# A change to a kernel

A Trainium2 kernel in Tile for eight cores. Each change is traced through the code before it is run; then its result is given, and at the end why.

## The inputs

From the reference program:

~~~python
D_MODEL = 1024
BATCH = 1
SEQ = 1024
DEPTH = 1
CHUNK = 64
Q_BLOCK = 128
SB_HEAD_DIM = 64
SB_HEADS = D_MODEL // 128
SB_WIDTH = SB_HEADS * SB_HEAD_DIM
SSM_WIDTH = D_MODEL // 2
SSM_GROUP = 16
SSM_GROUPS = SSM_WIDTH // SSM_GROUP
SSM_STATE = 64
N_MEM = 256
XA_HEADS = 4
XA_HEAD_DIM = D_MODEL // XA_HEADS
D_FF = 11 * D_MODEL // 4
CONV_WIDTH = 3
RMS_EPS = 1e-6
IN_WIDTH = 3 * SB_WIDTH + SSM_WIDTH + 2 * D_MODEL
kernel_name = "hybrid_stickbreak_s5_memxattn_convffn"
_drawn_inputs = setup_float32
def setup_float32(seed: int = 0) -> dict:
    key = jax.random.key(0)
    ks = jax.random.split(key, 32)
    L, D, G, P, C = DEPTH, D_MODEL, SSM_GROUPS, SSM_STATE, SSM_GROUP
    gain = lambda k: 1.0 + _normal(k, (L, D), 0.05)
    return {
        "x": _normal(ks[0], (BATCH, SEQ, D), 1.0),
        "mem": _normal(ks[1], (BATCH, N_MEM, D), 1.0),
        "norm_mix_pre": gain(ks[2]),
        "norm_mix_post": gain(ks[3]),
        "w_in": _normal(ks[4], (L, D, IN_WIDTH), D ** -0.5),
        "b_gate": _normal(ks[5], (L, 2 * D), 0.01),
        "ssm_a_re": -0.5 + _normal(ks[6], (L, G, P), 0.01),
        "ssm_a_im": jnp.pi * jnp.arange(P, dtype=jnp.float32)[None, None, :] + _normal(ks[7], (L, G, P), 0.01),
        "ssm_log_dt": jax.random.uniform(ks[8], (L, G), jnp.float32, math.log(1e-3), math.log(1e-1)),
        "ssm_b_re": _normal(ks[9], (L, G, P, C), (2 * C) ** -0.5),
        "ssm_b_im": _normal(ks[10], (L, G, P, C), (2 * C) ** -0.5),
        "ssm_c_re": _normal(ks[11], (L, G, C, P), (2 * P) ** -0.5),
        "ssm_c_im": _normal(ks[12], (L, G, C, P), (2 * P) ** -0.5),
        "ssm_d": _normal(ks[13], (L, SSM_WIDTH), 1.0),
        "ssm_w_glu": _normal(ks[14], (L, SSM_WIDTH, SSM_WIDTH), SSM_WIDTH ** -0.5),
        "ssm_b_glu": _normal(ks[15], (L, SSM_WIDTH), 0.01),
        "w_branch_attn": _normal(ks[16], (L, SB_WIDTH, D), SB_WIDTH ** -0.5),
        "w_branch_ssm": _normal(ks[17], (L, SSM_WIDTH, D), SSM_WIDTH ** -0.5),
        "w_out": _normal(ks[18], (L, D, D), D ** -0.5),
        "norm_xa_pre": gain(ks[19]),
        "norm_xa_post": gain(ks[20]),
        "norm_mem": gain(ks[21]),
        "xa_wq": _normal(ks[22], (L, D, D), D ** -0.5),
        "xa_wk": _normal(ks[23], (L, D, D), D ** -0.5),
        "xa_wv": _normal(ks[24], (L, D, D), D ** -0.5),
        "xa_wo": _normal(ks[25], (L, D, D), D ** -0.5),
        "norm_ffn_pre": gain(ks[26]),
        "norm_ffn_post": gain(ks[27]),
        "ffn_w_up": _normal(ks[28], (L, D, 2 * D_FF), D ** -0.5),
        "ffn_conv_w": _normal(ks[29], (L, CONV_WIDTH, 2 * D_FF), CONV_WIDTH ** -0.5),
        "ffn_conv_b": _normal(ks[30], (L, 2 * D_FF), 0.01),
        "ffn_w_down": _normal(ks[31], (L, D_FF, D), D_FF ** -0.5),
    }
def setup_float32(seed=0):
    import zlib
    import numpy as np
    out = dict(_drawn_inputs(seed))
    spreads = {}
    factors = {'b_gate': 8.0,
     'ssm_a_re': 64.0,
     'ssm_b_re': 3.708,
     'ssm_b_im': 3.676,
     'ssm_c_re': 3.647,
     'ssm_c_im': 3.682,
     'ssm_b_glu': 33.472,
     'ffn_conv_b': 7.978}
    for name, (base, spread) in spreads.items():
        noise = np.random.default_rng([zlib.crc32(name.encode()), seed]).standard_normal(out[name].shape)
        drawn = base * np.exp(spread * noise) if base else spread * noise
        out[name] = __import__('jax').numpy.asarray(drawn.astype(out[name].dtype))
    for name, factor in factors.items():
        out[name] = (out[name] * factor).astype(out[name].dtype)
    return out
def setup_inputs():
    return {k: jnp.asarray(v).astype(jnp.bfloat16) for k, v in setup_float32(0).items()}
~~~

## The kernel

This version passes the check below. Parts that the changes do not touch are left out, as marked.

~~~python
import numpy as np
import ml_dtypes
from concourse import mybir
import concourse.bass as bass
AF = mybir.ActivationFunctionType
OP = mybir.AluOpType
BF = mybir.dt.bfloat16
F32 = mybir.dt.float32
AX = mybir.AxisListType
G8 = [list(range(8))]
EPS = 1e-6
MAGIC = 12582912.0
TWO_PI = 6.2831845
NT = 50 + 258
# ... lines 15 to 33 left out
def _bf16_consts():
    ident = np.eye(128, dtype=np.float32)
    kk = np.arange(128)[:, None]
    cc = np.arange(128)[None, :]
# ... lines 38 to 40 left out
    return np.concatenate([ident, negtri, negones, mask], axis=1).astype(ml_dtypes.bfloat16)
def _f32_consts():
    top = (np.arange(128) < 64)[:, None]
    offs = [(0.0, -0.25), (0.25, 0.0), (0.5, 0.25), (0.25, 0.5), (0.5, 0.75), (0.75, 0.0)]
    expo = np.zeros((128, 50), np.float32)
    off = np.zeros((128, 50), np.float32)
    for i, (a, b) in enumerate(offs):
        e = np.arange(7, -1, -1) if i < 3 else np.arange(1, 9)
        expo[:, i * 8:i * 8 + 8] = e[None, :]
        off[:, i * 8:i * 8 + 8] = np.where(top, a, b)
# ... lines 51 to 65 stand in the diff
    with tc.sbuf_pool(name="S", bufs=1) as S, tc.psum_pool(name="P", bufs=1) as P:
        def T(zone, name, shape, dt=BF, at=None):
            n = 1
            for s in shape[1:]:
                n *= s
            n *= 4 if dt == F32 else 2
            n = (n + 31) // 32 * 32
            if at is None:
                at = zones[zone][0]
                zones[zone][0] += n
                assert zones[zone][0] <= zones[zone][1], (zone, name, zones[zone])
            return S.tile(list(shape), dt, name=name, offset=at)
        def MM(name="mm", shape=(128, 512), dt=F32):
            return P.tile(list(shape), dt, name=name, tag="mm", bufs=4)
# ... lines 80 to 86 stand in the diff
            with tc.collective(replica_groups=G8, shared_outs=[dst[:]], sems=1) as cc:
                (r_,) = cc.sems
                if rearrange is not None:
                    n = cc.remote_dma_broadcast_einops(kw.pop("dview", dst[:]), src, remote_sem=r_, rearrange=rearrange, **kw)
                else:
                    n = cc.remote_dma_broadcast_einops(kw.pop("dview", dst[:]), src, remote_sem=r_, repeat=repeat)
                cc.wait_inc(r_, n, acquire=[dst[:]])
# ... lines 94 to 107 stand in the diff
        x2 = T("misc", "x2", [128, 1024])
        gB = [T("misc", f"gB{i}", [128, 1024]) for i in range(3)]
        gates = T("misc", "gates", [128, 8, 2, 128])
        yall = T("misc", "yall", [128, 4, 128])
        oall = T("misc", "oall", [128, 4, 128])
# ... lines 113 to 121 left out
        wdn = T("w", "wdn", [128, 3, 1024], at=wup0)
        wup = T("w", "wup", [128, 8, 704], at=wup0 + 6144)
# ... lines 124 to 128 left out
        junk2 = T("mn", "junk2", [128, 1024])
        cf = T("mn", "cf", [128, nC])
        ph = T("mn", "ph", [128, 4, NT], F32)
        mag = T("mn", "mag", [128, 4, 50], F32)
# ... lines 133 to 145 stand in the diff
        wk = T("work", "wk", [128, 8, 256])
        wv = T("work", "wv", [128, 8, 256])
        wo = T("work", "wo", [128, 2, 1024])
        kT = T("work", "kTv", [128, 4, 128])
        def rowsrc(ap):
            return ap.rearrange("(r c) -> r c", c=128)
        w_in = ins["w_in"][0].rearrange("(k p) n -> p k n", p=128)
# ... lines 153 to 175 stand in the diff
        SP.dma_start(out=memt[:], in_=ins["mem"][0])
# ... lines 177 to 188 stand in the diff
            src = ins[nm][0].rearrange("(r k a) n -> k r a n", r=8, k=4)
            for kt in range(4):
                SP.dma_start(out=w_[:, kt, :], in_=src[kt])
        for h in range(2):
            SP.dma_start(out=xown[64 * h:64 * h + 64, :], in_=ins["x"][0, bass.ds(pid * 64 + 512 * h, 64), :])
        SP.dma_start(out=wout[:], in_=ins["w_out"][0].rearrange("(k p) n -> p k n", p=128))
        for i, nm in enumerate(("norm_mix_post", "norm_xa_post", "norm_ffn_post")):
            SP.dma_start(out=gB[i][:], in_=ins[nm][0:1, :].to_broadcast([128, 1024]))
        cws = ins["ffn_conv_w"][0]
# ... lines 198 to 202 left out
        def rstd(dst, src, eps=EPS):
            V.tensor_scalar(src, src, 1.0 / 1024, eps, OP.mult, OP.add)
            GP.tensor_tensor(dst, src, negh[:, 0:1], OP.pow)
        with tc.manual_schedule(engines={mybir.EngineType.Activation}):
# ... lines 207 to 211 left out
            dt, lr, fr, f8, r8, tm, den, wre, wim, t2, cre1, cim1 = [small[:, 4 * i:4 * i + 4] for i in range(12)]
            A.activation(dt, dtl[:], AF.Exp)
            V.tensor_tensor(lr, are, dt, OP.mult)
            V.tensor_tensor(fr, aim, dt, OP.mult)
            V.tensor_scalar(fr, fr, 1.0 / (2 * np.pi), None, OP.mult)
            V.tensor_scalar(tm, fr, MAGIC, -MAGIC, OP.add, OP.add)
            V.tensor_tensor(fr, fr, tm, OP.subtract)
# ... lines 219 to 232 stand in the diff
            tx = T("work", "tx", [128, 4, 50], F32)
            def xnorm(i):
                xi = xin[:, i, :]
                if i % 2 == 0:
                    A.activation(junk[:], xi, AF.Square, accum_out=ss[:, i:i + 1])
                else:
                    V.tensor_tensor_reduce(junk2[:], xi, xi, 1.0, 0.0, OP.mult, OP.add, ss[:, i:i + 1])
                rstd(rs[:, i:i + 1], ss[:, i:i + 1])
                V.tensor_scalar(xi, xi, rs[:, i:i + 1], None, OP.mult)
            def xtrans(g):
                for kp in range(4):
                    tp = TP()
                    tpv = tp[:].rearrange("p (b t) -> p b t", b=2)
                    for b in range(2):
                        for i in range(4):
                            PE.transpose(tpv[:, b, i * 128:(i + 1) * 128],
                                         xin[:, 4 * g + i, (2 * kp + b) * 128:(2 * kp + b + 1) * 128], ident)
                    for b in range(2):
                        k = 2 * kp + b
                        dst = hT[:, k, g * 512:(g + 1) * 512]
                        if b == 0:
                            A.activation(dst, tpv[:, b, :], AF.Copy, scale=g_mix[:, k:k + 1])
                        else:
# ... lines 256 to 271 stand in the diff
            KT = T("work", "KT", [128, 1024])
            vsb = T("work", "vsb", [128, 8, 128])
            GP.memset(QT[64:128, :], 0.0)
            GP.memset(KT[64:128, :], 0.0)
            GP.memset(vsb[:, :, 64:128], 0.0)
            for g in range(2):
                ps = MM("qk")
                for k in range(8):
                    mm(ps[:], wi[:, k, 0:2, :], hT[:, k, g * 512:(g + 1) * 512], k == 0, k == 7)
# ... lines 281 to 287 left out
            bw = T("work", "bw", [128, 2, 4, 16], F32)
            ta = T("work", "ta", [128, 512], F32)
            tb = T("work", "tb", [128, 512], F32)
# ... lines 291 to 293 left out
            V.tensor_tensor(t2, aim, aim, OP.mult)
            V.tensor_tensor(den, den, t2, OP.add)
            V.reciprocal(den, den)
            V.tensor_tensor(wre, cre1, are, OP.mult)
            V.tensor_tensor(t2, cim1, aim, OP.mult)
            V.tensor_tensor(wre, wre, t2, OP.add)
            V.tensor_tensor(wre, wre, den, OP.mult)
            V.tensor_tensor(wim, cim1, are, OP.mult)
# ... lines 302 to 307 stand in the diff
            V.tensor_tensor(bw[:, 0], braw[:, 0], wreb, OP.mult)
            V.tensor_tensor(tav, braw[:, 1], wimb, OP.mult)
            V.tensor_tensor(bw[:, 0], bw[:, 0], tav, OP.subtract)
            V.tensor_tensor(bw[:, 1], braw[:, 1], wreb, OP.mult)
            V.tensor_tensor(tav, braw[:, 0], wimb, OP.mult)
            V.tensor_tensor(bw[:, 1], bw[:, 1], tav, OP.add)
            blp = T("work", "blp", [128, 4, 15, 16])
            bl2 = T("work", "bl2", [128, 4, 8, 16])
            GP.memset(blp[:, :, 8:15, :], 0.0)
            ct = T("work", "ct", [128, 2, 4, 16], F32)
            cr = T("work", "cr", [128, 4, 16])
            g1 = T("work", "g1", [128, 4, 8, 16])
            g2 = T("work", "g2", [128, 4, 8, 16])
            ga = T("work", "ga", [128, 512], F32)
            gb_ = T("work", "gb_", [128, 512], F32)
            tp = TP()
            PE.transpose(tp[:, 0:64], craw[:, 0:2, :].rearrange("p a b -> p (a b)"), ident[0:64, 0:64])
            PE.transpose(tp[:, 64:128], craw[:, 2:4, :].rearrange("p a b -> p (a b)"), ident[0:64, 0:64])
# ... lines 326 to 328 left out
            def outer2(E, a_, b_, dst, ca, ia, cb_, ib):
                tav4 = a_[:].rearrange("p (g m c) -> p g m c", g=4, m=8)
                tbv4 = b_[:].rearrange("p (g m c) -> p g m c", g=4, m=8)
                for (tv, c__, ti) in ((tav4, ca, ia), (tbv4, cb_, ib)):
# ... lines 333 to 342 stand in the diff
                PE.transpose(tp[:, g * 128:(g + 1) * 128], blp[:, g, 0:8, :].rearrange("p m c -> p (m c)"), ident)
                PE.transpose(tp[:, (4 + g) * 128:(5 + g) * 128], bl2[:, g].rearrange("p m c -> p (m c)"), ident)
            V.tensor_copy(blT[:].rearrange("p a b -> p (a b)"), tp[:])
            tsb = T("work", "tsb", [128, 4, 128])
            ps = MM("Tps")
            for g in range(4):
# ... lines 349 to 358 stand in the diff
            tp = TP()
            for k in range(8):
                PE.transpose(tp[:, k * 128:(k + 1) * 128], memt[:, k * 128:(k + 1) * 128], ident)
            V.tensor_tensor(mT[:], tp[:].rearrange("p (k t) -> p k t", k=8), g_mem.unsqueeze(2).to_broadcast([128, 8, 128]), OP.mult)
            ps = MM("kv")
            for i, w_ in enumerate((wk, wv)):
# ... lines 365 to 392 left out
            with tc.collective(replica_groups=G8, shared_outs=[Mall[:], Nall[:]], sems=1) as cc:
                (r_,) = cc.sems
                n = cc.remote_dma_broadcast_einops(Mall[:].rearrange("p r k m -> p r (k m)"), msl[:].rearrange("p k m -> p (k m)"), remote_sem=r_, repeat="R p f -> S p R f")
                n += cc.remote_dma_broadcast_einops(Nall[:], nsl[:], remote_sem=r_, repeat="R p f -> S p R f")
                cc.wait_inc(r_, n, acquire=[Mall[:], Nall[:]])
# ... lines 398 to 421 left out
            for c in range(2):
                prev = None
                for kb in range(4 * c + 2, -1, -1):
# ... lines 425 to 427 left out
                    if prev is None:
                        sso[c, kb] = (sp, no, w)
                    else:
                        ptile, po, pw = prev
                        sso[c, kb] = (sps, o_, w)
                        d = sps[:, o_:o_ + w]
                        s_ = sp[:, no:no + nw]
                        V.tensor_tensor(d[:, w - pw:w], s_[:, w - pw:w], ptile[:, po:po + pw], OP.add)
                        if w > pw:
# ... lines 437 to 481 stand in the diff
                for g in range(2):
                    ps = MM("gps")
# ... lines 484 to 496 stand in the diff
                    zmm(ps, c, kb, w, False)
                    last = (c, kb) not in sso
                    mm(ps[:, 0:w], negtri, sp[:, off_:off_ + w], False, last)
                    if not last:
                        tl, so, sw = sso[c, kb]
# ... lines 502 to 509 stand in the diff
                                     graw[:, s, :].rearrange("p (h r i) -> p h r i", h=2, i=64), AF.Tanh)
                    xchg(gates, gsb[:].rearrange("p r s i -> p (r s i)"), rearrange="R p (S f) -> S p R f",
                         dview=gates[:].rearrange("p r s i -> p r (s i)"))
                    A.activation(tb[:], ta[:], AF.Tanh, scale=2 * 0.7978845608028654)
                    for g in range(4):
                        gsl_ = slice(g * 128, (g + 1) * 128)
                        V.scalar_tensor_tensor(yg[:, :, g, :], tb[:, gsl_].rearrange("p (t c) -> p t c", t=8), 1.0,
                                               ysb[:, gsl_].rearrange("p (t c) -> p t c", t=8), OP.add, OP.mult)
                    tp = TP()
# ... lines 519 to 541 left out
            V.tensor_scalar(yh[:], yall[:], 0.5, None, OP.mult)
            ps = MM("glu")
            for b in range(4):
                for kt in range(4):
# ... lines 546 to 553 stand in the diff
                for h in range(2):
                    ps = MM("br")
                    for b in range(4):
                        for kt in range(4):
                            mm(ps[:, b * 128:(b + 1) * 128], w_[:, kt, (4 * h + b) * 128:(4 * h + b + 1) * 128],
                               src[:, kt, :], kt == 0, kt == 3)
                    sl = slice(4 * h, 4 * h + 4)
                    V.scalar_tensor_tensor(dst[:, sl, :], gates[:, sl, s, :], 1.0, ps[:].rearrange("p (b t) -> p b t", b=4), OP.add, OP.mult)
                    if s == 0:
                        V.tensor_tensor(mga[:, sl, :], mga[:, sl, :], mgs[:, sl, :], OP.add)
            jk = [T(fz, f"jk{i}", [128, 512]) for i in range(2)]
# ... lines 565 to 598 stand in the diff
                PE.transpose(tp[:, k * 128:(k + 1) * 128], x1[:, k * 128:(k + 1) * 128], ident)
# ... lines 600 to 606 stand in the diff
            for hh_ in range(2):
                ps = MM("sc")
                for k in range(8):
                    mm(ps[:], h2T[:, k, :], Mall[:, 4 * hh_:4 * hh_ + 4, k, :], k == 0, k == 7)
                hs = slice(2 * hh_, 2 * hh_ + 2)
                V.tensor_reduce(nmx[:, hs], ps[:].rearrange("p (h m) -> p h m", h=2), AX.X, OP.max, negate=True)
                V.tensor_scalar(nb[:, hs], nmx[:, hs], rs2, None, OP.mult)
# ... lines 614 to 618 left out
                for q in range(2):
                    hd = 2 * hh_ + q
                    pv = pexp[:, 2 * hd:2 * hd + 2, :].rearrange("p a b -> p (a b)")
                    V.tensor_scalar(pv, pv, sm[:, hd:hd + 1], None, OP.mult)
                tp = TP()
                for b in range(4):
                    PE.transpose(tp[:, b * 128:(b + 1) * 128], pexp[:, 4 * hh_ + b, :], ident)
                V.tensor_copy(pT[:, 4 * hh_:4 * hh_ + 4, :].rearrange("p a b -> p (a b)"), tp[:, 0:512])
            xacc = [MM("xacc") for q in range(4)]
# ... lines 628 to 635 stand in the diff
            for h in range(2):
                V.tensor_scalar(half(h3h, h), half(x2, h), rs3, None, OP.mult)
            for j in range(4):
                if j % 2 == 0:
                    tp = TP()
# ... lines 641 to 651 stand in the diff
                    ns.append(cc.remote_dma_broadcast_einops(h3a[j][:].rearrange("p r e t -> p r (e t)"), h3T[j][:].rearrange("p e t -> p (e t)"),
                                                             remote_sem=cc.sems[j], repeat="R p f -> S p R f"))
                for j in range(4):
                    cc.wait_inc(cc.sems[j], ns[j], acquire=[h3a[j][:]])
            rowsb = [128, 128, 96]
            U = [T(fz, f"U{b}", [128, 1026]) for b in range(6)]
            act = T(fz, "act", [128, 3, 1024])
            cc_ = [T(fz, f"cc{b}", [128, 512]) for b in range(6)]
            t1_ = [T(fz, f"t1{b}", [128, 512]) for b in range(2)]
            t0_ = [T(fz, f"t0{b}", [128, 512]) for b in range(2)]
            for b in range(6):
                GP.memset(U[b][:, 0:2], 0.0)
            bo = [0, 3, 1, 4, 2, 5]
            def wcol(b):
                gv, j = divmod(b, 3)
                return gv * 352 + j * 128, rowsb[j]
# ... lines 668 to 676 stand in the diff
                            mm(pss[b][0:m, :], wup[:, k, c0:c0 + m], h3a[k // 2][:, :, k % 2, 0:64], k == 0, k == 7)
                for n_, b in enumerate(bo):
                    c0, m = wcol(b)
                    gv, j = divmod(b, 3)
                    if h == 1:
                        pss[b] = MM("up")[:]
                        for k in range(8):
                            mm(pss[b][0:m, :], wup[:, k, c0:c0 + m], h3a[k // 2][:, :, k % 2, 64:128], k == 0, k == 7)
                    p_ = pss[b][0:m, :]
# ... lines 686 to 688 left out
                    cc = cc_[b][0:m, :]
# ... lines 690 to 694 left out
                    V.tensor_tensor(t1, t1, t0, OP.add)
                    V.tensor_tensor(cc, cc, t1, OP.add)
                    if gv == 1:
                        cg = cc_[j][0:m, :]
                        A.activation(cg, cg, AF.Gelu_apprx_tanh)
                        V.tensor_tensor(act[0:m, j, 512 * h:512 * h + 512], cg, cc, OP.mult)
            og = T("ffn", "og", [128, 8, 1024], at=mn0)
# ... lines 702 to 727 stand in the diff
                    for b4 in range(4):
# ... lines 729 to 737 stand in the diff
~~~

## The check

Each version is built for the chip and then run in the instruction-level simulator with its race detector on. The run must end, and the outputs must be finite and agree with the reference within bounds. A version can fail by a data race, a semaphore race, a deadlock, NaN or inf, wrong values, a read of memory that it has not written, or a refusal by the build. The simulator fills memory that was never written with NaN and refuses most reads of bytes that still belong to an earlier tile. Tile gives a tile its slot at its first write; tiles of one tag take their slots in the order in which the code first writes them, while other ready work may be reordered; a deadlock over slots is found when the kernel is built.

## Change 1, to the kernel above

~~~diff
--- before.py
+++ after.py
@@ -51,15 +51,14 @@
     expo[:, 48:50] = 1.0
     off[:, 48] = 0.25
     j = np.arange(129, dtype=np.float32)
-    jv = np.broadcast_to(np.concatenate([j, j])[None, :], (128, 258))
-    joff = np.broadcast_to(np.concatenate([np.full(129, 0.25), np.zeros(129)])[None, :], (128, 258))
-    return np.concatenate([expo, off, jv, joff], axis=1).astype(ml_dtypes.bfloat16)
+    jv = np.broadcast_to(j[None, :], (128, 129))
+    return np.concatenate([expo, off, jv], axis=1).astype(ml_dtypes.bfloat16)
 def kernel(tc, ins, outs):
     nc = tc.nc
     V, A, PE, GP, SP = nc.vector, nc.scalar, nc.tensor, nc.gpsimd, nc.sync
     cb_d = nc.inline_tensor(_bf16_consts(), "cbf")
     cf_d = nc.inline_tensor(_f32_consts(), "cf32")
-    nC = 50 + 50 + 258 + 258
+    nC = 50 + 50 + 129
     K = 1024
     zones = {"misc": [0, 25 * K], "w": [25 * K, 84 * K], "mn": [84 * K, 116 * K],
              "work": [116 * K, 207 * K + 800], "ffn": [116 * K, 207 * K], "xr": [84 * K, 100 * K], "late": [0, 0]}
@@ -80,7 +79,7 @@
         def TP(name="tp"):
             return P.tile([128, 1024], BF, name=name, tag="tp", bufs=2)
         def ACC(name="acc"):
-            return P.tile([128, 1024], F32, name=name, tag="acc", bufs=1)
+            return P.tile([128, 512], F32, name=name, tag="acc", bufs=2)
         def mm(out, l, r, s, e):
             PE.matmul(out, l, r, start=s, stop=e)
         def xchg(dst, src, rearrange=None, repeat=None, **kw):
@@ -94,14 +93,14 @@
         cb = T("misc", "cb", [128, 512])
         ident, negtri, negones, maskm = [cb[:, i * 128:(i + 1) * 128] for i in range(4)]
         vec = T("misc", "vec", [128, 16], F32)
-        vec2 = T("misc", "vec2", [128, 30], F32)
+        vec2 = T("misc", "vec2", [128, 34], F32)
         cw = T("misc", "cw", [128, 24], F32)
         small = T("misc", "small", [128, 64], F32)
         sm2 = T("misc", "sm2", [128, 12], F32)
         negh = T("misc", "negh", [128, 8], F32)
         bhalf = T("misc", "bhalf", [128, 8], F32)
-        ss = T("misc", "ss", [128, 32], F32)
-        rs = T("misc", "rs", [128, 32], F32)
+        ss = T("misc", "ss", [128, 48], F32)
+        rs = T("misc", "rs", [128, 48], F32)
         sq4 = T("misc", "sq4", [128, 8], F32)
         xown = T("misc", "xown", [128, 1024])
         x1 = T("misc", "x1", [128, 1024])
@@ -133,13 +132,12 @@
         braw = T("mn", "braw", [128, 2, 4, 16])
         craw = T("mn", "craw", [64, 4, 64])
         rows_a = T("work", "rows_a", [16, 128])
-        rows_c = T("work", "rows_c", [30, 128])
+        rows_c = T("work", "rows_c", [34, 128])
         rows_b = T("work", "rows_b", [4, 768])
         hT = T("work", "hT", [128, 8, 1024])
         wi = T("work", "wi", [128, 8, 4, 64])
         wg = T("work", "wg", [128, 8, 2, 128])
         dtl = T("work", "dtl", [128, 4])
-        dcol = T("work", "dcol", [128, 4])
         memt = T("mn", "memt", [128, 1024])
         zones["late"] = [zones["work"][0], zones["work"][0] + 16 * K]
         wq = T("work", "wq", [128, 8, 256])
@@ -153,23 +151,22 @@
         xsrc = ins["x"][0].rearrange("(i p) n -> p i n", p=128)
         for i in range(4):
             SP.dma_start(out=xin[:, 2 * i:2 * i + 2, :], in_=xsrc[:, 2 * i:2 * i + 2, :])
-        for hlf in range(2):
-            A.dma_start(out=rows_a[8:12, hlf * 64:hlf * 64 + 64], in_=ins["ssm_a_re"][0])
-            A.dma_start(out=rows_a[12:16, hlf * 64:hlf * 64 + 64], in_=ins["ssm_a_im"][0])
+        A.dma_start(out=rows_a[8:12, :].rearrange("g (h p) -> g h p", h=2), in_=ins["ssm_a_re"][0].unsqueeze(1).to_broadcast([4, 2, 64]))
+        A.dma_start(out=rows_a[12:16, :].rearrange("g (h p) -> g h p", h=2), in_=ins["ssm_a_im"][0].unsqueeze(1).to_broadcast([4, 2, 64]))
+        A.dma_start(out=dtl[:], in_=ins["ssm_log_dt"][0:1, :].to_broadcast([128, 4]))
         A.dma_start(out=rows_a[0:8, :], in_=rowsrc(ins["norm_mix_pre"][0]))
-        A.dma_start(out=cb[:], in_=cb_d[:])
-        A.dma_start(out=dtl[:], in_=ins["ssm_log_dt"][0:1, :].to_broadcast([128, 4]))
-        A.dma_start(out=cf[:], in_=cf_d[:])
+        GP.dma_start(out=cb[:], in_=cb_d[:])
+        GP.dma_start(out=cf[:], in_=cf_d[:])
         GP.memset(negh[:], -0.5)
         GP.memset(rows_b[:], 0.0)
         pid = SP.partition_id()
         for j in range(4):
             SP.dma_start(out=wi[:, :, j, :], in_=w_in[:, :, bass.ds(pid * 64 + 512 * j, 64)])
-        for hlf in range(2):
-            SP.dma_start(out=braw[hlf * 64:hlf * 64 + 64, 0], in_=ins["ssm_b_re"][0].rearrange("g p c -> p g c"))
-            SP.dma_start(out=braw[hlf * 64:hlf * 64 + 64, 1], in_=ins["ssm_b_im"][0].rearrange("g p c -> p g c"))
-        for q, nm in enumerate(("ssm_c_re", "ssm_c_re", "ssm_c_im", "ssm_c_im")):
-            SP.dma_start(out=craw[:, q, :], in_=ins[nm][0].rearrange("g c p -> (g c) p"))
+        SP.dma_start(out=braw[0:64, 0], in_=ins["ssm_b_re"][0].rearrange("g p c -> p g c"))
+        SP.dma_start(out=braw[0:64, 1], in_=ins["ssm_b_im"][0].rearrange("g p c -> p g c"))
+        SP.dma_start(out=craw[:, 0:2, :], in_=ins["ssm_c_re"][0].rearrange("g c p -> (g c) p").unsqueeze(1).to_broadcast([64, 2, 64]))
+        SP.dma_start(out=craw[:, 2:4, :], in_=ins["ssm_c_im"][0].rearrange("g c p -> (g c) p").unsqueeze(1).to_broadcast([64, 2, 64]))
+        SP.dma_start(out=rows_c[30:34, :].rearrange("g (s c) -> g s c", c=16), in_=ins["ssm_d"][0].rearrange("(g c) -> g c", c=16).unsqueeze(1).to_broadcast([4, 8, 16]))
         SP.dma_start(out=rows_c[0:8, :], in_=rowsrc(ins["norm_xa_pre"][0]))
         SP.dma_start(out=rows_c[8:16, :], in_=rowsrc(ins["norm_mem"][0]))
         SP.dma_start(out=rows_c[16:24, :], in_=rowsrc(ins["norm_ffn_pre"][0]))
@@ -177,12 +174,8 @@
         for w_, nm in ((wk, "xa_wk"), (wv, "xa_wv"), (wq, "xa_wq")):
             SP.dma_start(out=w_[:], in_=ins[nm][0].rearrange("(k p) n -> p k n", p=128))
         SP.dma_start(out=wo[:], in_=ins["xa_wo"][0].rearrange("(k p) n -> p k n", p=128))
-        for kt in range(4):
-            SP.dma_start(out=rows_c[24 + kt:25 + kt, :].rearrange("o (r a) -> o r a", a=16),
-                         in_=ins["ssm_b_glu"][0].rearrange("(r k a) -> k r a", k=4, a=16)[kt:kt + 1])
+        SP.dma_start(out=rows_c[24:28, :].rearrange("k (r a) -> k r a", a=16), in_=ins["ssm_b_glu"][0].rearrange("(r k a) -> k r a", k=4, a=16))
         SP.dma_start(out=rows_c[28:30, :], in_=ins["b_gate"][0].rearrange("(s n) -> s n", s=2)[:, bass.ds(pid * 128, 128)])
-        for s in range(8):
-            SP.dma_start(out=dcol[s * 16:(s + 1) * 16, :], in_=ins["ssm_d"][0].rearrange("(g c) -> c g", c=16))
         for s in range(2):
             SP.dma_start(out=wg[:, :, s, :], in_=w_in[:, :, bass.ds(pid * 128 + 2048 + 1024 * s, 128)])
         for (w_, nm) in ((wglu, "ssm_w_glu"), (wbs, "w_branch_ssm"), (wba, "w_branch_attn")):
@@ -219,14 +212,13 @@
             V.tensor_scalar(f8, fr, 8.0, None, OP.mult)
             V.tensor_scalar(tm, f8, MAGIC, -MAGIC, OP.add, OP.add)
             V.tensor_tensor(f8, f8, tm, OP.subtract)
-            A.activation(r8, lr, AF.Exp, scale=8.0)
             ph2 = T("work", "ph2", [128, 4, NT], F32)
             expo, off = cf[:, 0:50], cf[:, 50:100]
-            jv, joff = cf[:, 100:358], cf[:, 358:616]
+            jv = cf[:, 100:229]
             for g in range(4):
                 V.scalar_tensor_tensor(ph[:, g, 0:50], expo, fr[:, g:g + 1], off, OP.mult, OP.add)
-                V.scalar_tensor_tensor(ph[:, g, 50:NT], jv, f8[:, g:g + 1], joff, OP.mult, OP.add)
-                A.activation(mag[:, g, :], expo, AF.Exp, scale=lr[:, g:g + 1])
+                GP.tensor_scalar(ph[:, g, 50:179], jv, f8[:, g:g + 1], 0.25, OP.mult, OP.add)
+                GP.tensor_scalar(ph[:, g, 179:NT], jv, f8[:, g:g + 1], None, OP.mult)
             V.tensor_scalar(ph2[:], ph[:], MAGIC, -MAGIC, OP.add, OP.add)
             V.tensor_tensor(ph[:], ph[:], ph2[:], OP.subtract)
             tri = ph2
@@ -256,16 +248,19 @@
                             V.tensor_scalar(dst, tpv[:, b, :], g_mix[:, k:k + 1], None, OP.mult)
             for i in range(4):
                 xnorm(i)
+            A.activation(r8, lr, AF.Exp, scale=8.0)
+            for g in range(4):
+                A.activation(mag[:, g, :], expo, AF.Exp, scale=lr[:, g:g + 1])
+            for i in range(4, 8):
+                xnorm(i)
+            xtrans(0)
             A.activation(ph2[:], ph[:], AF.Sin, scale=TWO_PI)
             V.tensor_tensor(tx[:], tri[:, :, 0:50], mag[:], OP.mult)
-            xtrans(0)
-            for i in range(4, 8):
-                xnorm(i)
             xtrans(1)
             A.activation(junk[:], memt[:], AF.Square, accum_out=ss[:, 8:9])
             tp = TP()
-            PE.transpose(tp[:, 0:30], rows_c[0:30, :], ident[0:30, 0:30])
-            V.tensor_copy(vec2[:], tp[:, 0:30])
+            PE.transpose(tp[:, 0:34], rows_c[:, :], ident[0:34, 0:34])
+            V.tensor_copy(vec2[:], tp[:, 0:34])
             g_xa, g_mem, g_ffn = [vec2[:, 8 * i:8 * i + 8] for i in range(3)]
             V.tensor_scalar(bhalf[:, 0:6], vec2[:, 24:30], 0.5, None, OP.mult)
             QT = T("work", "QT", [128, 1024])
@@ -302,6 +297,7 @@
             V.tensor_tensor(t2, cre1, aim, OP.mult)
             V.tensor_tensor(wim, wim, t2, OP.subtract)
             V.tensor_tensor(wim, wim, den, OP.mult)
+            GP.tensor_copy(braw[64:128], braw[0:64])
             tav = ta[:, 0:64].rearrange("p (g c) -> p g c", g=4)
             wreb = wre.unsqueeze(2).to_broadcast([128, 4, 16])
             wimb = wim.unsqueeze(2).to_broadcast([128, 4, 16])
@@ -333,10 +329,10 @@
                     E.tensor_tensor(tv, c__.unsqueeze(2).to_broadcast([128, 4, 8, 16]),
                                     tx[:, :, 8 * ti:8 * ti + 8].unsqueeze(3).to_broadcast([128, 4, 8, 16]), OP.mult)
                 E.tensor_tensor(dst, tav4, tbv4, OP.add)
+            outer2(GP, ga, gb_, blp[:, :, 0:8, :], bw[:, 0], 1, bw[:, 1], 2)
+            outer2(GP, ga, gb_, bl2[:], bw[:, 0], 0, bw[:, 1], 1)
             outer2(GP, ga, gb_, g1[:], ct[:, 0], 3, ct[:, 1], 4)
             outer2(GP, ga, gb_, g2[:], ct[:, 0], 4, ct[:, 1], 5)
-            outer2(V, ta, tb, blp[:, :, 0:8, :], bw[:, 0], 1, bw[:, 1], 2)
-            outer2(V, ta, tb, bl2[:], bw[:, 0], 0, bw[:, 1], 1)
             blT = T("work", "blT", [128, 8, 128])
             tp = TP()
             for g in range(4):
@@ -349,10 +345,48 @@
                 for t in range(8):
                     mm(ps[:, g * 128 + t * 16:g * 128 + t * 16 + 16],
                        blp[:, g, 7 - t:15 - t, :].rearrange("p m c -> p (m c)"), cr[:, g, :], True, True)
-            dcf = small[:, 48:52]
-            V.tensor_copy(dcf, dcol[:])
+            dcf = vec2[:, 30:34]
             for g in range(4):
                 V.scalar_tensor_tensor(tsb[:, g, :], ident, dcf[:, g:g + 1], ps[:, g * 128:(g + 1) * 128], OP.mult, OP.add)
+            ups = MM("ups")
+            for s in range(8):
+                for k in range(8):
+                    mm(ups[:, s * 64:(s + 1) * 64], hT[:, k, s:1024:8], wi[:, k, 3, :], k == 0, k == 7)
+            usb = T("work", "usb", [128, 4, 8, 16])
+            V.tensor_copy(usb[:], ups[:].rearrange("p (s g c) -> p g s c", s=8, g=4))
+            usT = T("work", "usT", [128, 4, 128])
+            tp = TP()
+            for g in range(4):
+                PE.transpose(tp[:, g * 128:(g + 1) * 128], usb[:, g].rearrange("p s c -> p (s c)"), ident)
+            V.tensor_copy(usT[:].rearrange("p a b -> p (a b)"), tp[:, 0:512])
+            vps, wps = MM("vps"), MM("wps")
+            for g in range(4):
+                mm(vps[:, g * 128:(g + 1) * 128], blT[:, g, :], usT[:, g, :], True, True)
+                mm(wps[:, g * 128:(g + 1) * 128], blT[:, 4 + g, :], usT[:, g, :], True, True)
+            za = ta[:].rearrange("p (g j) -> p g j", g=4)
+            zb = tb[:].rearrange("p (g j) -> p g j", g=4)
+            V.tensor_tensor(za, vps[:].rearrange("p (g j) -> p g j", g=4), tri[:, :, 51:179], OP.mult)
+            V.tensor_tensor(zb, wps[:].rearrange("p (g j) -> p g j", g=4), tri[:, :, 180:308], OP.mult)
+            V.tensor_tensor(za, za, zb, OP.add)
+            zz = T("work", "zz", [128, 4, 129], F32)
+            GP.memset(zz[:, :, 0:1], 0.0)
+            for g in range(4):
+                V.tensor_tensor_scan(zz[:, g, 1:129], r8[:, g:g + 1].to_broadcast([128, 128]), za[:, g, :], 0.0, OP.mult, OP.add)
+            zc = T("work", "zc", [128, 4, 128])
+            zs = T("work", "zs", [128, 4, 128])
+            V.tensor_tensor(zc[:], zz[:, :, 0:128], tri[:, :, 50:178], OP.mult)
+            V.tensor_tensor(zs[:], zz[:, :, 0:128], tri[:, :, 179:307], OP.mult)
+            yps = MM("yps")
+            for g in range(4):
+                o = yps[:, g * 128:(g + 1) * 128]
+                mm(o, usT[:, g, :], tsb[:, g, :], True, False)
+                mm(o, zc[:, g, :], g1[:, g].rearrange("p t c -> p (t c)"), False, False)
+                mm(o, zs[:, g, :], g2[:, g].rearrange("p t c -> p (t c)"), False, True)
+            ysb = T("work", "ysb", [128, 512], F32)
+            V.tensor_scalar(ysb[:], yps[:], 0.5, None, OP.mult)
+            V.tensor_tensor(ta[:], ysb[:], ysb[:], OP.mult)
+            V.tensor_scalar(ta[:], ta[:], 4 * 0.044715, 1.0, OP.mult, OP.add)
+            V.tensor_tensor(ta[:], ta[:], ysb[:], OP.mult)
             rstd(rs[:, 8:9], ss[:, 8:9])
             V.tensor_scalar(memt[:], memt[:], rs[:, 8:9], None, OP.mult)
             mT = T("xr", "mT", [128, 8, 128])
@@ -437,45 +471,6 @@
                             V.tensor_copy(d[:, 0:w - pw], s_[:, 0:w - pw])
                         o_ += w
                     prev = sso[c, kb]
-            ups = MM("ups")
-            for s in range(8):
-                for k in range(8):
-                    mm(ups[:, s * 64:(s + 1) * 64], hT[:, k, s:1024:8], wi[:, k, 3, :], k == 0, k == 7)
-            usb = T("late", "usb", [128, 4, 8, 16])
-            V.tensor_copy(usb[:], ups[:].rearrange("p (s g c) -> p g s c", s=8, g=4))
-            usT = T("work", "usT", [128, 4, 128])
-            tp = TP()
-            for g in range(4):
-                PE.transpose(tp[:, g * 128:(g + 1) * 128], usb[:, g].rearrange("p s c -> p (s c)"), ident)
-            V.tensor_copy(usT[:].rearrange("p a b -> p (a b)"), tp[:, 0:512])
-            vps, wps = MM("vps"), MM("wps")
-            for g in range(4):
-                mm(vps[:, g * 128:(g + 1) * 128], blT[:, g, :], usT[:, g, :], True, True)
-                mm(wps[:, g * 128:(g + 1) * 128], blT[:, 4 + g, :], usT[:, g, :], True, True)
-            za = ta[:].rearrange("p (g j) -> p g j", g=4)
-            zb = tb[:].rearrange("p (g j) -> p g j", g=4)
-            V.tensor_tensor(za, vps[:].rearrange("p (g j) -> p g j", g=4), tri[:, :, 51:179], OP.mult)
-            V.tensor_tensor(zb, wps[:].rearrange("p (g j) -> p g j", g=4), tri[:, :, 180:308], OP.mult)
-            V.tensor_tensor(za, za, zb, OP.add)
-            zz = T("work", "zz", [128, 4, 129], F32)
-            GP.memset(zz[:, :, 0:1], 0.0)
-            for g in range(4):
-                V.tensor_tensor_scan(zz[:, g, 1:129], r8[:, g:g + 1].to_broadcast([128, 128]), za[:, g, :], 0.0, OP.mult, OP.add)
-            zc = T("late", "zc", [128, 4, 128])
-            zs = T("late", "zs", [128, 4, 128])
-            V.tensor_tensor(zc[:], zz[:, :, 0:128], tri[:, :, 50:178], OP.mult)
-            V.tensor_tensor(zs[:], zz[:, :, 0:128], tri[:, :, 179:307], OP.mult)
-            yps = MM("yps")
-            for g in range(4):
-                o = yps[:, g * 128:(g + 1) * 128]
-                mm(o, usT[:, g, :], tsb[:, g, :], True, False)
-                mm(o, zc[:, g, :], g1[:, g].rearrange("p t c -> p (t c)"), False, False)
-                mm(o, zs[:, g, :], g2[:, g].rearrange("p t c -> p (t c)"), False, True)
-            ysb = T("late", "ysb", [128, 512], F32)
-            V.tensor_scalar(ysb[:], yps[:], 0.5, None, OP.mult)
-            V.tensor_tensor(ta[:], ysb[:], ysb[:], OP.mult)
-            V.tensor_scalar(ta[:], ta[:], 4 * 0.044715, 1.0, OP.mult, OP.add)
-            V.tensor_tensor(ta[:], ta[:], ysb[:], OP.mult)
             graw = T("late", "graw", [128, 2, 1024])
             gsb = T("work", "gsb", [128, 8, 2, 128])
             for s in range(2):
@@ -484,13 +479,13 @@
                     for k in range(8):
                         mm(ps[:], wg[:, k, s, :], hT[:, k, g * 512:(g + 1) * 512], k == 0, k == 7)
                     A.activation(graw[:, s, g * 512:(g + 1) * 512], ps[:], AF.Identity, scale=0.5, bias=bhalf[:, 4 + s:5 + s])
-            wt = [T("work", f"wt{i}", [128, 512]) for i in range(2)]
-            yg = T("work", "yg", [128, 8, 4, 16])
-            yT = T("work", "yT", [64, 1024])
-            oacc = ACC("oacc")
+            wt = [T("late", f"wt{i}", [128, 512]) for i in range(2)]
+            yg = T("late", "yg", [128, 8, 4, 16])
+            yT = T("late", "yT", [64, 1024])
             pat = dict(rearrange="R (k a) (S f) -> S R a k f", sizes=dict(a=16))
             oTv = oT[:].rearrange("p (r h i) -> p h r i", h=2, i=64)
             for c in range(2):
+                oacc = ACC("oacc")
                 for n_, kb in enumerate(range(0, 4 * c + 4)):
                     off_, w = spo[c, kb]
                     ps = MM("z2")
@@ -502,8 +497,8 @@
                         mm(ps[:, w - sw:w], negones, tl[:, so:so + sw], False, True)
                     wtt = wt[n_ % 2]
                     A.activation(wtt[:, 0:w], ps[:, 0:w], AF.Exp)
-                    mm(oacc[:, c * 512 + 512 - w:c * 512 + 512], vsb[:, kb, :], wtt[:, 0:w], n_ == 0, kb == 4 * c + 3)
-                V.tensor_copy(oTv[:, c], oacc[0:64, c * 512:c * 512 + 512].rearrange("p (r i) -> p r i", i=64))
+                    mm(oacc[:, 512 - w:512], vsb[:, kb, :], wtt[:, 0:w], n_ == 0, kb == 4 * c + 3)
+                V.tensor_copy(oTv[:, c], oacc[0:64, :].rearrange("p (r i) -> p r i", i=64))
                 if c == 0:
                     for s in range(2):
                         A.activation(gsb[:, :, s, :].rearrange("p r (h i) -> p h r i", h=2),
@@ -546,8 +541,6 @@
                     mm(ps[:, b * 128:(b + 1) * 128], wglp[:, kt, b, :], yall[:, kt, :], kt == 0, kt == 3)
             for b in range(4):
                 A.activation(th[:, b, :], ps[:, b * 128:(b + 1) * 128], AF.Tanh, scale=0.5, bias=bhalf[:, b:b + 1])
-            for k in range(8):
-                A.activation(wup[:, k, :], wup[:, k, :], AF.Copy, scale=g_ffn[:, k:k + 1])
             V.scalar_tensor_tensor(osm[:].rearrange("p a b -> p (a b)"), th[:].rearrange("p a b -> p (a b)"), 1.0,
                                    yh[:].rearrange("p a b -> p (a b)"), OP.add, OP.mult)
             for (w_, src, dst, s) in ((wbs, osm, mgs, 1), (wba, oall, mga, 0)):
@@ -565,34 +558,35 @@
             gf = [T(fz, f"gf{i}", [128, 512]) for i in range(2)]
             def half(t, h):
                 return t[:, h * 512:(h + 1) * 512]
-            def comb(dst, s2, rows, eps):
-                V.tensor_scalar(s2[rows, 2:3], s2[rows, 0:1], s2[rows, 1:2], 1.0 / 1024, OP.add, OP.mult)
-                V.tensor_scalar(s2[rows, 2:3], s2[rows, 2:3], eps, None, OP.add)
-                GP.tensor_tensor(dst, s2[rows, 2:3], negh[rows, 0:1], OP.pow)
+            def tree(s4, t2, rows, n, eps, dst):
+                if n == 4:
+                    V.tensor_tensor(t2[rows, 0:1], s4[rows, 0:1], s4[rows, 1:2], OP.add)
+                    V.tensor_scalar(t2[rows, 1:2], s4[rows, 2:3], t2[rows, 0:1], eps, OP.add, OP.add)
+                else:
+                    V.tensor_scalar(t2[rows, 1:2], s4[rows, 0:1], eps, None, OP.add)
+                GP.tensor_scalar(dst, s4[rows, n - 1:n], t2[rows, 1:2], -0.5, OP.add, OP.pow)
             def post(accp, res, gb, dst, si, rows=slice(0, 128), eps=EPS):
-                s2 = ss[:, si:si + 3]
-                s4 = sq4[:, 4 * (si % 2):4 * (si % 2) + 4]
+                s4, t2 = ss[:, si:si + 4], ss[:, si + 4:si + 6]
                 for q in range(4):
                     h, o = divmod(q, 2)
-                    A.activation(jk[h][rows, o * 256:o * 256 + 256], accp[q][rows, 0:256], AF.Square, accum_out=s4[rows, q:q + 1])
+                    A.activation(jk[h][rows, o * 256:o * 256 + 256], accp[q][rows, 0:256], AF.Square, scale=1.0 / 32, accum_out=s4[rows, q:q + 1])
                     V.tensor_tensor(gf[h][rows, o * 256:o * 256 + 256], accp[q][rows, 0:256], gb[rows, q * 256:(q + 1) * 256], OP.mult)
                 r_ = rs[rows, si:si + 1]
-                V.tensor_tensor(s2[rows, 0:2], s4[rows, 0:2], s4[rows, 2:4], OP.add)
-                comb(r_, s2, rows, eps)
+                tree(s4, t2, rows, 4, eps, r_)
                 for h in range(2):
                     V.scalar_tensor_tensor(dst[rows, h * 512:(h + 1) * 512], gf[h][rows, :], r_, res[rows, h * 512:(h + 1) * 512], OP.mult, OP.add)
             ALL = slice(0, 128)
             def presq(xn, si):
-                s2 = ss[:, si:si + 3]
+                s4, t2 = ss[:, si:si + 4], ss[:, si + 4:si + 6]
                 for h in range(2):
-                    A.activation(jk[h][:], half(xn, h), AF.Square, accum_out=s2[:, h:h + 1])
-                comb(rs[:, si:si + 1], s2, ALL, EPS)
+                    A.activation(jk[h][:], half(xn, h), AF.Square, scale=1.0 / 32, accum_out=s4[:, h:h + 1])
+                tree(s4, t2, ALL, 2, EPS, rs[:, si:si + 1])
                 return rs[:, si:si + 1]
             macc = [MM("macc") for q in range(4)]
             for q in range(4):
                 for k in range(8):
                     mm(macc[q][:, 0:256], mga[:, k, :], wout[:, k, q * 256:(q + 1) * 256], k == 0, k == 7)
-            post(macc, xown, gB[0], x1, 9, eps=4 * EPS)
+            post(macc, xown, gB[0], x1, 10, eps=4 * EPS)
             h2T = T(fz, "h2T", [128, 8, 128])
             tp = TP()
             for k in range(8):
@@ -600,7 +594,7 @@
                 if k == 3:
                     A.activation(h2T[:, 0:4, :].rearrange("p k t -> p (k t)"), tp[:, 0:512], AF.Copy)
             V.tensor_copy(h2T[:, 4:8, :].rearrange("p k t -> p (k t)"), tp[:, 512:1024])
-            rs2 = presq(x1, 12)
+            rs2 = presq(x1, 16)
             pexp = T(fz, "pexp", [128, 8, 128])
             pT = T(fz, "pT", [128, 8, 128])
             nmx, nb, sm = sm2[:, 0:4], sm2[:, 4:8], sm2[:, 8:12]
@@ -628,8 +622,8 @@
             for q in range(4):
                 for k in range(8):
                     mm(xacc[q][:, 0:256], pT[:, k, :], Nall[:, k, q * 256:(q + 1) * 256], k == 0, k == 7)
-            post(xacc, x1, gB[1], x2, 15)
-            rs3 = presq(x2, 18)
+            post(xacc, x1, gB[1], x2, 22)
+            rs3 = presq(x2, 28)
             h3h = T(fz, "h3h", [128, 1024])
             h3T = [T(fz, f"h3T{j}", [128, 2, 128]) for j in range(4)]
             h3a = [T(fz, f"h3a{j}", [128, 8, 2, 128]) for j in range(4)]
@@ -641,11 +635,11 @@
                 for e in range(2):
                     k = 2 * j + e
                     PE.transpose(tp[:, (k % 4) * 128:(k % 4 + 1) * 128], h3h[:, k * 128:(k + 1) * 128], ident)
-                tv = tp[:, (j % 2) * 256:(j % 2) * 256 + 256]
-                if j % 2 == 0:
-                    V.tensor_copy(h3T[j][:].rearrange("p e t -> p (e t)"), tv)
-                else:
-                    A.activation(h3T[j][:].rearrange("p e t -> p (e t)"), tv, AF.Copy)
+                    tv = tp[:, (k % 4) * 128:(k % 4 + 1) * 128]
+                    if e == 0:
+                        V.tensor_scalar(h3T[j][:, e, :], tv, g_ffn[:, k:k + 1], None, OP.mult)
+                    else:
+                        A.activation(h3T[j][:, e, :], tv, AF.Copy, scale=g_ffn[:, k:k + 1])
             with tc.collective(replica_groups=G8, shared_outs=[h3a[j][:] for j in range(4)], sems=4) as cc:
                 ns = []
                 for j in range(4):
@@ -668,9 +662,8 @@
             for h in range(2):
                 pss = {}
                 if h == 0:
-                    ac = ACC("upacc")
                     for n_, b in enumerate(bo):
-                        pss[b] = MM("up")[:] if n_ < 4 else half(ac, n_ - 4)
+                        pss[b] = (MM("up") if n_ < 4 else ACC("upa"))[:]
                     for k in range(8):
                         for b in bo:
                             c0, m = wcol(b)
@@ -702,26 +695,23 @@
             fin = T("ffn", "fin", [128, 1024])
             part = [[T(fz, f"pt{h}{q}", [128, 8, 4, 64]) for q in range(2)] for h in range(2)]
             recv = [[T("ffn", f"rc{h}{q}", [128, 8, 4, 64], at=mn0 + 16 * K + (2 * h + q) * 4 * K) for q in range(2)] for h in range(2)]
-            for h in range(2):
-                with tc.collective(replica_groups=G8, shared_outs=[recv[h][q][:] for q in range(2)], sems=2) as cc:
-                    ns = []
-                    for q in range(2):
-                        for b4 in range(4):
-                            b = 4 * q + b4
-                            ps = MM("dn")
-                            for j in range(3):
-                                m = rowsb[j]
-                                mm(ps[:], wdn[0:m, j, b * 128:(b + 1) * 128], act[0:m, j, 512 * h:512 * h + 512], j == 0, j == 2)
-                            dst = part[h][q][:, :, b4, :]
-                            pv = ps[:].rearrange("p (s i) -> p s i", i=64)
-                            if b % 2 == 0:
-                                A.activation(dst, pv, AF.Copy)
-                            else:
-                                V.tensor_copy(dst, pv)
-                        ns.append(cc.remote_dma_broadcast_einops(recv[h][q][:].rearrange("p r b i -> p r (b i)"), part[h][q][:].rearrange("p s b i -> p (s b i)"),
-                                                                 remote_sem=cc.sems[q], rearrange="R p (S f) -> S p R f"))
-                    for q in range(2):
-                        cc.wait_inc(cc.sems[q], ns[q], acquire=[recv[h][q][:]])
+            def down(h, q):
+                for b4 in range(4):
+                    b = 4 * q + b4
+                    ps = ACC("dn")
+                    for j in range(3):
+                        m = rowsb[j]
+                        mm(ps[:], wdn[0:m, j, b * 128:(b + 1) * 128], act[0:m, j, 512 * h:512 * h + 512], j == 0, j == 2)
+                    dst = part[h][q][:, :, b4, :]
+                    pv = ps[:].rearrange("p (s i) -> p s i", i=64)
+                    if b % 2 == 0:
+                        A.activation(dst, pv, AF.Copy)
+                    else:
+                        V.tensor_copy(dst, pv)
+            def send(cc, h, q):
+                return cc.remote_dma_broadcast_einops(recv[h][q][:].rearrange("p r b i -> p r (b i)"), part[h][q][:].rearrange("p s b i -> p (s b i)"),
+                                                      remote_sem=cc.sems[q], rearrange="R p (S f) -> S p R f")
+            def final(h):
                 rows = slice(64 * h, 64 * h + 64)
                 fa = [MM("facc") for q in range(4)]
                 for q in range(2):
@@ -729,9 +719,24 @@
                         b = 4 * q + b4
                         for r in range(8):
                             mm(fa[b // 2][rows, (b % 2) * 128:(b % 2) * 128 + 128], recv[h][q][:, r, b4, :], ident, r == 0, r == 7)
-                post(fa, x2, gB[2], fin, 21 + 3 * h, rows=rows)
+                post(fa, x2, gB[2], fin, 34 + 6 * h, rows=rows)
+            def gather(h):
+                rows = slice(64 * h, 64 * h + 64)
                 with tc.collective(replica_groups=G8, shared_outs=[og[rows]], sems=1) as cc:
                     (r_,) = cc.sems
                     n = cc.remote_dma_broadcast_einops(og[rows], fin[rows, :], remote_sem=r_, repeat="R p f -> S p R f")
                     cc.wait_inc(r_, n, acquire=[og[rows]])
                 SP.dma_start(out=outs[0][0, 512 * h:512 * h + 512].rearrange("(r p) n -> p r n", p=64), in_=og[rows])
+            for h in range(2):
+                with tc.collective(replica_groups=G8, shared_outs=[recv[h][q][:] for q in range(2)], sems=2) as cc:
+                    ns = []
+                    for q in range(2):
+                        down(h, q)
+                        ns.append(send(cc, h, q))
+                        if h == 1 and q == 0:
+                            final(0)
+                    for q in range(2):
+                        cc.wait_inc(cc.sems[q], ns[q], acquire=[recv[h][q][:]])
+            gather(0)
+            final(1)
+            gather(1)
~~~

### Trace

1. Hunks in order.
- Constants: `jv` shrinks to 129 columns, `joff` goes, `nC` becomes 229.
- `ACC` becomes [128,512] F32, two buffers.
- misc zone: `vec2` 34 columns, `ss` and `rs` 48.
- `rows_c` has 34 rows and `dcol` is gone.
- DMAs: `rows_a`, `craw`, `rows_c[24:28]` and `rows_c[30:34]` become single transfers; `cb` and `cf` move to GP; `braw` loads its lower half only.
- Phases: `r8` and `mag` activations move; two GP `tensor_scalar` fill `ph[:, g, 50:NT]`.
- xnorm/xtrans order; 34-row transpose.
- `GP.tensor_copy(braw[64:128], braw[0:64])`; `outer2` for `blp` and `bl2` on GP.
- S5 block moves ahead of the memory block; `usb`, `zc`, `zs`, `ysb` go to work; `wt`, `yg`, `yT` go to late.
- `oacc` per `c`; `wup` scaling removed; norm helpers rewritten; `h3T` scaled by `g_ffn`; up and down PSUM tags; tail reordered.

2. Constants. 50+50+129 = 229, and the slice `cf[:, 100:229]` has 129 columns. Integers to 128 and the value 0.25 are exact in bf16. `ph[:, g, 50:179]` and `179:NT` (308) are 129 each. The old `joff` was 0.25 for the first 129 and 0 for the rest, which the immediates `0.25` and `None` reproduce. `f8` is a [128,1] F32 scalar and all operands are in SBUF, so GpSimd may touch them.

3. PSUM. Tag mm: four banks. Tag tp: 1024 bf16 = 2 KiB, two banks. Tag acc: before one tile of 4 KiB, now two of 512×4 = 2 KiB. The total stays 8 banks, and each acc tile is one bank, which one matmul may fill.

4. misc bytes. `vec2` goes from 120 (128 padded) to 136 (160); `ss` and `rs` from 128 to 192 each: +160 in all. Printed tiles come to 2144 + 6144 (`xown`, `x1`, `x2`) + 6144 (`gB`) + 4096 (`gates`) + 2048 (`yall`, `oall`) = 20576 of 25600. The allocations of lines 113 to 121 are left out, so the total cannot be formed; growth is small.

5. Row loads. `rows_a[8:12]` viewed as [4,2,64] gets the 4×64 source twice, as the old half loop did. `craw[:, 0:2, :]` likewise receives c_re in slots 0 and 1. For `rows_c[24:28]`, row k, column r*16+a is b_glu[(r,k,a)], as in the old loop. `rows_c[30+g, s*16+c]` = d[g*16+c]; transposed, `vec2[s*16+c, 30+g]` equals the old `dcol[s*16+c, g]`. Rows 0:8, 8:16, 16:24, 24:28, 28:30 and 30:34 are all written before the transpose. A source may repeat by a zero step, as the Trainium skill says under its DMA rules; no destination element is named twice.

6. Does anything read `braw[64:128]` before the copy writes it? The printed first readers are `V.tensor_tensor(bw[:, 0], braw[:, 0], wreb, ...)` and its successors, after the copy in code order; Tile makes VectorE wait on GpSimd. Is a GpSimd copy from start partition 0 to 64 legal? Both starts are quadrant boundaries, with 64 partitions each. The Trainium skill describes cores owning 16 partitions each and gives no explicit rule on an output with another start. It remains a point of risk rather than a found fault. The source comes by DMA, not from a previous Pool instruction, so the stale read between Q7 cores does not arise there.

7. `outer2` on GP runs four times through `ga` and `gb_`. All operands are elementwise on the same 128 partitions, so each core meets only its own data between Pool instructions. `blp[:, :, 8:15, :]` is zeroed by the earlier memset and the slice 0:8 is disjoint. `ta` is free of `outer2` now; its last use before the S5 block is `tav`, and `za` writes it whole.

8. Activation runs in a manual order. New order: Square of xnorm 0..3 (even i), `r8`, four `mag`, xnorm 4..7, xtrans(0), Sin, xtrans(1). `lr`, `expo` and `ph` are produced by earlier code lines, and `tx` follows both Sin and `mag`. xtrans(0) needs only xin 0..3, and xtrans(1) needs 4..7, normalised before. Each activation depends only on earlier code, so no cycle closes here.

9. S5 block earlier. `hT` is complete after xtrans(1); `wi` is loaded; `blT`, `tsb`, `g1`, `g2`, `cr`, `r8` and `tri` precede it. MM order is `Tps`, `ups`, `vps`, `wps`, `yps`, then `kv`; at most `vps` and `wps` with one neighbour are live, below four. `tri[:, :, 51:179]` is j=1..128 cosine, `180:308` the sine, unchanged.

10. Space of that move. late starts where `wq` does: `wq`, `wk`, `wv`, `wo` are 4096 bytes each. `usb` would hit `wq` before its last reader if it had stayed there; it now has its own work bytes. Into work: 1024+1024+1024+2048 = 5120. Out: `wt` 2048, `yg` 1024, `yT` 2048 = 5120; `dcol` leaves 32 more. late holds 4096+5120 = 9216, as before. `graw` is first written after the Mall/Nall collective, and `wt`, `yg` and `yT` later, so waiting on readers of the `wq`..`wv` bytes points backward in code.

11. `oacc`. For c=0, kb=0..3 write `oacc[:, 512-w:512]` with start at n_=0 and stop at kb=3; for c=1, kb=0..7 on the second slot. The column offset c*512 merely disappears. The read `oacc[0:64, :]` matches the earlier 512 columns, and each group now owns a bank.

12. Norms. Square with scale 1/32 accumulates x²/1024. n=4: t2[0]=s0+s1, t2[1]=s2+t2[0]+eps, then (s3+t2[1])^-0.5. n=2: (s1+s0+eps)^-0.5. Both agree with the former mean plus eps. Columns 10–15, 16–21, 22–27, 28–33, 34–39 and 40–45 are disjoint and below 48; 8 remains for `memt`. The pow stays on GpSimd, now with an immediate exponent, and its operands are SBUF F32.

13. `g_ffn`. Old: `wup[:, k, :]` scaled by `g_ffn[:, k]`. New: `h3T[j][:, e, :]`, k=2j+e, scaled by the same column on the same feature partition. The product is the same within rounding. First trip j=0: k=0 fills tp 0:128 and V reads it, k=1 fills 128:256 and A reads it. j=3: k=6,7 use 256:512 of the tile made at j=2. The next transpose shares a bank with the preceding read; Tile's bank tracking orders the pair.

14. h=1 takes MM one at a time, each slot released by a consumer that stands earlier.

15. Tail. down(0,0), down(0,1), waits on `recv[0]`; then down(1,0), send, final(0), down(1,1), send, waits; then gather(0), final(1), gather(1). `dn` uses acc and `facc` mm, so final(0) with four live tiles blocks no down. final(0) reads `recv[0]` after the first collective's acquire. `fin[0:64]` and `fin[64:128]` are disjoint, so final(1) does not touch what gather(0) sends. Could sending h=1 before any gather let a fast peer hit a semaphore of h=0? Each collective has its own `cc.sems` and declares distinct `recv[h]`; how the numbers are recycled is builder behaviour, not shown. Every core issues collectives in the same order and no wait precedes its sends, so no cross-core cycle closes.

16. Weighing. No wrong index, unwritten read or slot cycle was found. The riskiest new access is `braw[64:128]`, written by the GP copy and closed by that line standing before the printed `bw` products; its partition move and the unseen misc total carry remaining doubt. The forecast is a pass.

Verdict before the run: it passes the check (chance of passing: 76 in 100).

### Result

The version was refused by the build.

~~~text
AssertionError: tensor_scalar on nc.gpsimd: op0=add and op1=pow must each be one of bypass, add, subtract, mult, max, min, is_equal, is_gt, is_ge, is_le, is_lt, the Pool engine's TENSOR_SCALAR op set (neuron-cc: NCC_IXCG966 "Instruction engine check failed (Pool)"; a bit-vector op pair is a Vector-engine-only form there, NCC_IBIR766). not_equal and the bit-vector ops run on nc.vector.tensor_scalar; divide, pow, mod and abs_max on neither engine's tensor_scalar
~~~

## Trying a fix

The message refuses a `tensor_scalar` on `nc.gpsimd` with op0=add and op1=pow, because pow is outside the Pool engine's TENSOR_SCALAR op set. The line is the last one of `tree`, `GP.tensor_scalar(dst, s4[rows, n - 1:n], t2[rows, 1:2], -0.5, OP.add, OP.pow)`; the removed `comb` used `GP.tensor_tensor(..., negh[rows, 0:1], OP.pow)`, a form that the passing kernel builds. `nc.vector.tensor_scalar` is no way out, since the message bars pow there too. A repair must split off the last addition and take the power through `negh`. For n=4, `t2[rows, 0:1]` is free once the second addition has read it; for n=2 it is unused. Both `post` and `presq` go through `tree`, so one place suffices. The two new `ph` lines on GP use only mult and add, which the set allows.

~~~diff
--- before.py
+++ after.py
@@ -565,5 +565,6 @@
                 else:
                     V.tensor_scalar(t2[rows, 1:2], s4[rows, 0:1], eps, None, OP.add)
-                GP.tensor_scalar(dst, s4[rows, n - 1:n], t2[rows, 1:2], -0.5, OP.add, OP.pow)
+                V.tensor_tensor(t2[rows, 0:1], s4[rows, n - 1:n], t2[rows, 1:2], OP.add)
+                GP.tensor_tensor(dst, t2[rows, 0:1], negh[rows, 0:1], OP.pow)
             def post(accp, res, gb, dst, si, rows=slice(0, 128), eps=EPS):
                 s4, t2 = ss[:, si:si + 4], ss[:, si + 4:si + 6]
~~~

The patched pair computes (s + eps)^-0.5 from the same sums, with operands of equal shape on the same rows, and `rstd` already builds this pow form. It takes no new tile or column. Tile orders the reuse of `t2[rows, 0:1]` on VectorE and the handover to GpSimd. What remains is whatever the refusal hid: the tail with `final(0)` inside the second collective, its semaphores, and the partition-moving copy of `braw`. A pass is likelier than not. Chance of passing: 74 in 100.

The patched version passed the check.

The run confirms the split: an addition on VectorE, then `GP.tensor_tensor` with `OP.pow`. The patch cures the fault for the check; the patched version was not run on a chip. It gives up the fused add and power, at one VectorE instruction more per norm. That a repair "must" go "through `negh`" is too strong: `V.reciprocal` and a Sqrt activation could supply the power. The addition could also stand on GpSimd. No run tested the other hunks alone.

## Why change 1 failed

The rule that decides the case comes from the message: the ops that an engine accepts belong to the instruction, not to the engine alone. What GpSimd does as a `tensor_tensor` it need not do as a `tensor_scalar`. Before the change these lines were protected because the sum was formed first on the Vector engine and the exponent -0.5 was held in a tensor, so the power was never a `tensor_scalar` op.

On a chip. The build refuses this version, so no program exists and nothing reaches a chip.

The trace in hindsight. Step 12 went wrong. It checked the algebra of `tree` and closed legality with "The pow stays on GpSimd, now with an immediate exponent, and its operands are SBUF F32." That tested memory and dtype only, and took an op allowed in one instruction to be allowed in another. The printed code gave a hint: `rstd` fetches its exponent from `negh`, a tile filled by `GP.memset(negh[:], -0.5)`. A constant tile that the printed lines use only to carry an exponent suggests that the immediate form was not available. The op list itself is in the message.

Step 2 has the same gap: it closes the two Pool phase lines on memory, though mult and add are in the list.

Step 15's "no wait precedes its sends" holds only for a collective's own count. `gather(0)` sends `fin`, which `final(0)` makes from `recv[0]`. In the second collective, the Activation copies of `down(1, 1)` stand after the Square activations of `final(0)` in the manual order, so its second send stands behind the count of the first collective too. The sends into `recv[0]` need nothing from the later collectives, so the conclusion that no cycle closes stands, and the patched version passed.

To carry over. When a change moves an ALU op to another instruction or engine, check that op against the set allowed for that instruction on that engine, besides its operands' memory and dtype; the message bars `pow` in `tensor_scalar` on both Pool and VectorE.
